# A change to a kernel

A Trainium2 kernel in raw Bass. Each change is traced through the code before it is run; then its result is given, and at the end why.

## The inputs

From the reference program:

~~~python
D_MODEL = 1024
BATCH = 1
SEQ = 256
DEPTH = 1
RET_HEADS = 8
RET_HEAD_DIM = 128
RET_WIDTH = RET_HEADS * RET_HEAD_DIM
RET_CHUNK = 128
ROPE_BASE = 10000.0
GN_EPS = 1e-5
POOL_WINDOWS = (2, 4, 8, 16)
POOL_GROUPS = len(POOL_WINDOWS)
POOL_WIDTH = D_MODEL
POOL_GROUP = POOL_WIDTH // POOL_GROUPS
N_BRANCHES = 2
IN_WIDTH = 4 * RET_WIDTH + POOL_WIDTH + N_BRANCHES * D_MODEL
N_EXPERTS = 32
TOP_K = 4
D_FF = D_MODEL
SWIGLU_ALPHA = 1.702
SWIGLU_LIMIT = 7.0
EXPERT_BLOCK = 128
PLE_DIM = 256
RMS_EPS = 1e-6
kernel_name = "hybrid_retention_pool_moe_block"
_drawn_inputs = setup_inputs
def setup_inputs(seed: int = 0) -> dict:
    key = jax.random.key(seed)
    ks = jax.random.split(key, 24)
    f32 = jnp.float32
    nrm = lambda k, shape, scale: jax.random.normal(k, shape, f32) * scale
    L = DEPTH
    return {
        "x": nrm(ks[0], (BATCH, SEQ, D_MODEL), 1.0),
        "p": nrm(ks[1], (DEPTH, BATCH, SEQ, PLE_DIM), 1.0),
        "positions": jnp.broadcast_to(jnp.arange(SEQ, dtype=jnp.int32)[None], (BATCH, SEQ)),
        "g_mix_norm": 1.0 + nrm(ks[2], (L, D_MODEL), 0.05),
        "w_in": nrm(ks[3], (L, D_MODEL, IN_WIDTH), D_MODEL ** -0.5),
        "g_ret_norm": 1.0 + nrm(ks[4], (L, RET_WIDTH), 0.05),
        "w_pool": nrm(ks[5], (L, POOL_GROUPS, POOL_GROUP, POOL_GROUP), POOL_GROUP ** -0.5),
        "pool_scale": 1.0 + nrm(ks[6], (L, POOL_WIDTH), 0.05),
        "w_branch": nrm(ks[7], (L, N_BRANCHES, RET_WIDTH, D_MODEL), RET_WIDTH ** -0.5),
        "w_out": nrm(ks[8], (L, D_MODEL, D_MODEL), D_MODEL ** -0.5),
        "g_ffn_norm": 1.0 + nrm(ks[9], (L, D_MODEL), 0.05),
        "w_router": nrm(ks[10], (L, D_MODEL, N_EXPERTS), D_MODEL ** -0.5),
        "b_router": nrm(ks[11], (L, N_EXPERTS), 0.01),
        "w_gate_up": nrm(ks[12], (L, N_EXPERTS, D_MODEL, 2 * D_FF), D_MODEL ** -0.5),
        "b_gate_up": nrm(ks[13], (L, N_EXPERTS, 2 * D_FF), 0.01),
        "w_down": nrm(ks[14], (L, N_EXPERTS, D_FF, D_MODEL), D_FF ** -0.5),
        "b_down": nrm(ks[15], (L, N_EXPERTS, D_MODEL), 0.01),
        "g_ple_norm": 1.0 + nrm(ks[16], (L, D_MODEL), 0.05),
        "w_ple_gate": nrm(ks[17], (L, D_MODEL, D_MODEL), D_MODEL ** -0.5),
        "w_ple_proj": nrm(ks[18], (L, PLE_DIM, D_MODEL), PLE_DIM ** -0.5),
        "g_final": 1.0 + nrm(ks[19], (D_MODEL,), 0.05),
    }
def setup_inputs(seed=0):
    import zlib
    import numpy as np
    out = dict(_drawn_inputs(seed))
    spreads = {}
    factors = {'b_gate_up': 8.0, 'b_down': 8.0, 'g_ple_norm': 7.371}
    for name, (base, spread) in spreads.items():
        noise = np.random.default_rng([zlib.crc32(name.encode()), seed]).standard_normal(out[name].shape)
        drawn = base * np.exp(spread * noise) if base else spread * noise
        out[name] = __import__('jax').numpy.asarray(drawn.astype(out[name].dtype))
    for name, factor in factors.items():
        out[name] = (out[name] * factor).astype(out[name].dtype)
    return out
~~~

## The kernel

This version passes the check below. Parts that the changes do not touch are left out, as marked.

~~~python
from contextlib import ExitStack
import concourse.bass as bass
from concourse import mybir
F32 = mybir.dt.float32
F32R = mybir.dt.float32r
I32 = mybir.dt.int32
ALU = mybir.AluOpType
ACT = mybir.ActivationFunctionType
AX = mybir.AxisListType
P = 128
SEQ, D = 256, 1024
TILES = SEQ // P
KD = D // P
HEADS = 8
N_EXPERTS, TOP_K = 32, 4
WINDOWS = (2, 4, 8, 16)
BLOCK = 64
BLOCKS_MAX = SEQ // BLOCK
RMS_EPS, GN_EPS = 1e-6, 1e-5
LIMIT, ALPHA = 7.0, 1.702
BIG = 3.0e38
TWO_PI_HI, TWO_PI_MID = 6.28125, 0.0019350051879882812
TWO_PI_LO = 6.283185307179586 - TWO_PI_HI - TWO_PI_MID
# ... lines 24 to 29 stand in the diff
POOL_CHUNK = 2 * POOL_AFTER
BRANCH, OUT = len(COLUMN_BLOCKS), len(COLUMN_BLOCKS) + 4
MIXER_BLOCKS = OUT + 2
MIXER_CHUNKS = 2 * MIXER_BLOCKS + 1
PARTS = 4
PIECE = 2 * N
PIECES = 6
PAIRS = N_EXPERTS // 2
UNITS = 2
UP_ROWS, DOWN_ROWS = 1, 2
UPS, DOWNS = 2 * KD // UNITS, KD // UNITS
PER_TURN = UPS + DOWNS
PLACES = SLOTS // UNITS
FINE = 2 * KD
# ... lines 44 to 47 left out
BIGS = (PAIRS - 1) * PER_TURN + DOWNS
ALL_USED = FINE + BIGS
ROUTE_TURN, BIAS_TURN, EMBED_TURN, DRAIN_TURN = 7, 8, 9, 12
PLE_BLOCK = MIXER_BLOCKS
PROJ_UNIT, P_UNIT = 18, 19
PLE_RAW = (4, 5, 16, 17)
LAST_DOWN = (0, 1, 2, 3, 12, 13, 14, 15)
# ... lines 55 to 102 left out
def ahead(block):
    return min(PARTS * (block + 1) + PIECES, PARTS * MIXER_BLOCKS)
# ... lines 105 to 115 left out
G_MIX, G_RET, G_POOL, G_FFN, G_PLE = (KD * i for i in range(5))
# ... lines 117 to 143 left out
def build(nc, t):
    ctx = ExitStack()
    with ctx:
        def sem(name):
            return ctx.enter_context(nc.semaphore(name))
        def sb(name, shape, over=None, before=0):
            views = []
            if over:
                with ExitStack() as freed:
                    if before:
                        freed.enter_context(nc.sbuf_tensor(name + "_before", [P, before], F32))
                    for n, part in over:
                        views.append(freed.enter_context(nc.sbuf_tensor(n, part, F32R)))
            return [ctx.enter_context(nc.sbuf_tensor(name, shape, F32))] + views
# ... lines 158 to 163 left out
        B = {i: sb(f"B{i}", [P, 2048])[0] for i in (0, 1)}
        for unit, which in enumerate(MIXER_BUFFERS, MIXER_SLOTS + PIECES):
            B[which] = ring[:, unit, :]
        hT = B["hT"].rearrange("p (k s) -> p k s", k=KD)
        const, = sb("const", [P, N_CONST])
        vecs, = sb("vecs", [P, VEC_COLUMNS])
        small, = sb("small", [P, 64])
        late, = sb("late", [P, 2 * D])
        bias_split = ctx.enter_context(nc.sbuf_tensor("bias_split", [P, 2 * D], F32R))
# ... lines 173 to 177 left out
        tail_parts = (over_0, over_1)
        ps = ctx.enter_context(nc.psum_tensor("ps", [P, 8, N], F32))
# ... lines 180 to 182 left out
        def rows(buf, width=D):
            return buf[:, 0:TILES * width].rearrange("p (t n) -> p t n", t=TILES)
        def cols(buf):
            return buf[:, :].rearrange("p (k s) -> p k s", k=KD)
        q, ret = rows(B[0]), rows(B[0])
        k = rows(B[1])
        scoresT = B[1][:, D:2 * D].rearrange("p (c n) -> p c n", c=TILES)
# ... lines 190 to 207 left out
        scratch = B[8][:, D:2 * D]
        hg = B[0][:, 0:D].rearrange("p (k s) -> p k s", k=KD)
        gate, up, slot_rows = B[0][:, D:2 * D], B[1][:, 0:D], B[1][:, 0:D]
# ... lines 211 to 213 left out
        actT = B[1][:, D:2 * D].rearrange("p (k s) -> p k s", k=KD)
# ... lines 215 to 232 left out
        w_router = piece(KD * N_EXPERTS).rearrange("p (k e) -> p k e", k=KD)
# ... lines 234 to 240 left out
        p_in = ring[:, P_UNIT, 0:TILES * SEQ].rearrange("p (t n) -> p t n", t=TILES)
        w_proj = ring[:, PROJ_UNIT, :].rearrange("p (c n) -> p c n", c=2)
        ple = rows(ring[:, PROJ_UNIT, :])
        b_down = late[0:N_EXPERTS, 0:D]
        g_final = late[:, D:2 * D]
        last_actT = ring[:, P_UNIT, 0:D]
        tail_scratch = ring[:, LAST_DOWN[4], 0:D]
        result = rows(B[0])
# ... lines 249 to 254 stand in the diff
        bias_loaded, bias_hi, bias_ready = map(sem, ("bias_loaded", "bias_hi", "bias_ready"))
        router_loaded, late_loaded = sem("router_loaded"), sem("late_loaded")
        p_loaded, proj_loaded, stored = map(sem, ("p_loaded", "proj_loaded", "stored"))
        vec_order = sem("vec_order")
        mixer_loaded = [sem(f"mixer_loaded{i}") for i in range(MIXER_SLOTS)]
        hi_ready, lo_ready = sem("hi_ready"), sem("lo_ready")
        first_hi, first_lo = sem("first_hi"), sem("first_lo")
        piece_used = sem("piece_used")
        hT_hi, ypT_hi, yrT_hi, mT_hi = map(sem, ("hT_hi", "ypT_hi", "yrT_hi", "mT_hi"))
        out_first_tile = sem("out_first_tile")
        pool_projected = sem("pool_projected")
        blank_ready = sem("blank_ready")
# ... lines 267 to 273 stand in the diff
        rotated, qkT_psum, qkT_ready, kz_ready = map(sem, ("rotated", "qkT_psum", "qkT_ready", "kz_ready"))
        ret_psum, scores_ready, kv_ready, ret_read = map(sem, ("ret_psum", "scores_ready", "kv_ready", "ret_read"))
        square_in, squared, sig_g = sem("square_in"), sem("squared"), sem("sig_g")
        pool_psum, mixT_ready, ypT_ready = map(sem, ("pool_psum", "mixT_ready", "ypT_ready"))
        yret_ready, yrT_psum, yrT_ready = map(sem, ("yret_ready", "yrT_psum", "yrT_ready"))
        branch_read, mT_psum, mT_ready, x_ready = map(sem, ("branch_read", "mT_psum", "mT_ready", "x_ready"))
        logits_psum, exp_in, exp_ready = map(sem, ("logits_psum", "exp_in", "exp_ready"))
        mask_ready, comb_ready, route_psum, route_ready = map(sem, ("mask_ready", "comb_ready", "route_psum", "route_ready"))
        bias_psum, bias_read, ple_read = map(sem, ("bias_psum", "bias_read", "ple_read"))
        pT_psum, pT_ready, ple_psum = sem("pT_psum"), sem("pT_ready"), sem("ple_psum")
        gate_sig, out_ready = sem("gate_sig"), sem("out_ready")
        first = ExpertSemaphores(sem, "first")
        more = ExpertSemaphores(sem, "more")
        more.pair_done, more.order = sem("more_pair_done"), sem("more_order")
        used = first.chunk_used
        loaded = [sem(f"loaded{i}") for i in range(PLACES)]
        fine_loaded = mixer_loaded + [sem(f"fine_loaded{i}") for i in range(MIXER_SLOTS, FINE)]
        held_actT = {DRAIN_TURN: ring[:, P_UNIT, D:2 * D], PAIRS - 1: last_actT}
        first_loaded = loaded[0:2]
        half_down = sem("half_down")
        last_rows = sem("last_rows")
        xT_or_gate_loaded = [sem(f"xT_or_gate_loaded{i}") for i in range(PARTS)]
        block = ctx.enter_context(nc.Block())
        def two_banks(b):
            return ps[:, b:b + 2, :].rearrange("p b n -> p (b n)")
        def bank_cols(b, n=KD):
# ... lines 300 to 311 left out
        def is_last_down(s, pair, down):
            return s is first and down and pair == PAIRS - 1
        def chunk_number(pair, q, down):
            turn = pair + 1 if down else pair
            if turn == PAIRS:
                return (PAIRS - 1) * PER_TURN + q
# ... lines 318 to 328 left out
        def up_weights(s, pair, h, c):
            if is_fine(s, pair):
                return fine_place(FINE_UNITS[2 * c + h])
            side = h if s is first else 0
            return place(place_of(s, pair, c, False))[:, side * SLOT:(side + 1) * SLOT]
        def down_weights(s, pair, h, c):
            row = 2 * (c % DOWN_ROWS) + (h if s is first else 0)
            return place(place_of(s, pair, c // DOWN_ROWS, True))[:, row * D:(row + 1) * D]
# ... lines 337 to 344 left out
        def piece_of(p):
            at = PLE_RAW[p // 2 - 2 * PLE_BLOCK] if p >= PARTS * PLE_BLOCK else chunk_of(p) % MIXER_SLOTS
            return ring[:, at, (p % 2) * PIECE:(p % 2 + 1) * PIECE]
        def split_of(p):
            return w_split[:, p % PIECES, :, :]
        def piece_loaded(eng, p):
            if p >= PARTS * PLE_BLOCK:
                eng.wait_ge(xT_or_gate_loaded[p // 2 - 2 * PLE_BLOCK], 32)
# ... lines 353 to 392 left out
        def more_pairs(name, eng, body, skipped, before=None):
# ... lines 394 to 410 left out
        def _(sp):
# ... lines 412 to 421 left out
            def load_first(start, end, signal):
                block = t["mixer"][0].rearrange("p n -> (p n)")[P * start:P * end].rearrange("(p n) -> p n", p=P)
                sp.dma_start(ring[:, 0, start:end], block).then_inc(signal, 16)
# ... lines 425 to 440 left out
            def load_half(pair, q, down):
                g = chunk_number(pair, q, down)
                if g >= len(LATE_PLACES):
                    sp.wait_ge(used, RING.free_at[g])
# ... lines 445 to 447 left out
            def load_two(pair, q, down):
                g = chunk_number(pair, q, down)
                sp.wait_ge(used, RING.free_at[g])
# ... lines 451 to 462 left out
            def load_embedding():
                sp.wait_ge(used, RING.retired[1])
# ... lines 465 to 470 left out
            def wait_for_piece(unit):
                piece = PARTS * MIXER_BLOCKS - 1 - (PARTS * MIXER_BLOCKS - 1 - (unit - MIXER_SLOTS)) % PIECES
                sp.wait_ge(piece_used, piece + 1)
# ... lines 474 to 477 left out
            sp.wait_ge(piece_used, PARTS * (BRANCH + 3))
# ... lines 479 to 501 left out
            def body(j, e, low):
                pair, side = (e >> 1).with_bounds(min_val=0, max_val=PAIRS - 1), (e & 1).with_bounds(min_val=0, max_val=1)
# ... lines 504 to 519 left out
            def load_last_down(c):
                g = chunk_number(PAIRS - 1, c // 2, True)
                sp.wait_ge(used, RING.free_at[g])
                at = RING.place[g]
                to = place(at)[:, c % 2 * 2 * D:(c % 2 + 1) * 2 * D].rearrange("p (h n) -> p h n", h=2)
                signal = late_load[c // 2][0] if c % 2 else loaded[at]
                sp.dma_start(to, t["down"][PAIRS - 1, c // 4, :, c % 4]).then_inc(signal, 16)
            for turn in range(2, PAIRS):
# ... lines 528 to 531 left out
                if turn == DRAIN_TURN:
                    sp.wait_ge(route_ready, 1)
                    more_pairs("sp", sp, body, skipped, before=(used, used_down(first, DRAIN_TURN - 1)))
            for c in range(KD):
                load_last_down(c)
            for at, unit in enumerate(PLE_RAW):
                sp.wait_ge(used, RING.raw_free[at])
                sp.dma_start(ring[:, unit, :], t["mixer"][MIXER_CHUNKS + at]).then_inc(xT_or_gate_loaded[at], 16)
            for i in range(TILES):
                sp.wait_ge(scaled, i + 1)
# ... lines 542 to 544 left out
        @block.tensor
        def _(pe):
            def mm(out, lhsT, rhs, start, stop):
                return pe.matmul(out, lhsT, rhs, start=start, stop=stop, skip_group_check=True)
# ... lines 549 to 555 left out
            def transpose16(src, done, free=None):
                for j in range(KD // 2):
# ... lines 558 to 561 left out
            def products(piece, part, i, parts, n_bank):
                hi, lo = parts
                split = split_of(piece)
                out, tokens = ps[:, n_bank + i, :], slice(i * P, (i + 1) * P)
                for kk in range(2):
                    c, columns = 2 * part + kk, slice(kk * N, (kk + 1) * N)
                    mm(out, hi[:, c, tokens], split[:, 0, columns], c == 0, False)
                    mm(out, hi[:, c, tokens], split[:, 1, columns], False, False)
                    last = mm(out, lo[:, c, tokens], split[:, 0, columns], False, c == KD - 1)
                return last
            def project(block, parts, n_bank, ready=None, which=range(PARTS)):
                for part in which:
                    if ready:
                        pe.wait_ge(*ready(part))
                    pe.wait_ge(lo_ready, PARTS * block + part + 1)
                    products(PARTS * block + part, part, 0, parts, n_bank)
                    products(PARTS * block + part, part, 1, parts, n_bank).then_inc(piece_used, 1)
            def first_products():
                hi, lo = hT_parts
                split = split_of(0)
                for c in range(2):
                    columns = slice(c * N, (c + 1) * N)
                    tokens = [slice(i * P, (i + 1) * P) for i in range(TILES)]
# ... lines 585 to 589 left out
                    for i in range(TILES):
                        mm(ps[:, i, :], hi[:, c, tokens[i]], split[:, 0, columns], c == 0, False)
# ... lines 592 to 595 left out
                    for i in range(TILES):
                        mm(ps[:, i, :], hi[:, c, tokens[i]], split[:, 1, columns], False, False)
                    pe.wait_ge(hT_ready, c + 1)
                    for i in range(TILES):
                        last = mm(ps[:, i, :], lo[:, c, tokens[i]], split[:, 0, columns], False, False)
                last.then_inc(piece_used, 1)
            def project_by_tile(block, parts, n_bank, first_done):
                for part in range(PARTS):
# ... lines 604 to 611 stand in the diff
                    mm(ps[:, n, :], sel[0:2 * N_EXPERTS, :], bias_all[:, n * N:(n + 1) * N], True, False)
            pe.wait_ge(blank_ready, 1)
            for _ in range(WARM_UP):
                mm(ps[:, 6, 0:P], blank, blank, True, True)
            def column_block(j):
                if j >= 2:
                    pe.wait_ge(*block_read(j - 2))
                if j == 0:
                    first_products()
                    project(j, hT_parts, 0, lambda part: (hT_ready, 2 * part + 2), range(1, PARTS))
                else:
                    project(j, hT_parts, 2 * (j % 2))
            def scores(g):
# ... lines 625 to 630 left out
                for c in range(TILES):
                    for i in range(4):
                        h = 4 * g + i
                        last = mm(ps[:, 4 + c, i * P:(i + 1) * P], kT[:, h, c * P:(c + 1) * P],
# ... lines 635 to 638 left out
                for i in range(4):
                    h = 4 * g + i
                    last = mm(ps[:, 6, i * P:(i + 1) * P], k[:, 0, h * P:(h + 1) * P],
                              v[:, 0, h * P:(h + 1) * P], True, True)
                last.then_inc(ret_psum, 1)
            def inner(g):
                pe.wait_ge(scores_ready, 2 * g + 2)
                for c in range(TILES):
                    for i in range(4):
                        h = 4 * g + i
                        last = mm(ps[:, 4 + c, i * P:(i + 1) * P], scoresT[:, c, i * P:(i + 1) * P],
# ... lines 650 to 652 left out
                for i in range(4):
                    h = 4 * g + i
                    last = mm(ps[:, 7, i * P:(i + 1) * P], qT[:, h, P:2 * P], kv[:, i * P:(i + 1) * P], True, True)
                last.then_inc(ret_psum, 1)
            def pool_mix():
                pe.wait_ge(ret_read, 2)
                for j in range(4):
                    for kk in range(2):
# ... lines 661 to 664 left out
                        mm(out[:, 0:P], uc[0], const[:, m:m + P], True, True)
                        mm(out[:, P:2 * P], uc[0], const[:, m + P:m + 2 * P], True, False)
                        last = mm(out[:, P:2 * P], uc[1], const[:, m + 2 * P:m + 3 * P], False, True)
                    last.then_inc(pool_psum, 1)
            def pool_project():
# ... lines 670 to 672 left out
                for m in range(KD):
                    for kk in range(2):
                        last = mm(ps[:, 4 + m // 2, (m % 2) * SEQ:(m % 2 + 1) * SEQ],
# ... lines 676 to 709 left out
            for unit in range(4):
# ... lines 711 to 714 left out
                if unit == 0:
                    pe.wait_ge(ypT_ready, KD)
# ... lines 717 to 720 left out
            def finish_by_tile(half, n):
# ... lines 722 to 728 left out
                pe.wait_ge(x_ready, TILES)
                for j in range(2):
                    transpose_bank(x, 4 + j, j, xT_psum)
                for part, piece in pieces:
                    products(piece, part, 1, mergedT_parts, 2 * n).then_inc(piece_used, 1)
            for turn in range(4):
# ... lines 735 to 738 left out
                for which in range(2):
# ... lines 740 to 743 left out
                    products(piece, part, 1, mergedT_parts, 2 * n).then_inc(piece_used, 1)
# ... lines 745 to 756 left out
            for i in range(TILES):
                pe.wait_ge(x_ready, TILES + i + 1)
# ... lines 759 to 765 left out
            for c in range(4, KD):
                if c % 2 == 0:
                    pe.wait_ge(hT_ready, KD + c // 2 - 1)
# ... lines 769 to 780 left out
            mm(ps[:, 4, N_EXPERTS:2 * N_EXPERTS], ones, mask[:, 0, :], False, True).then_inc(route_psum, 1)
# ... lines 782 to 828 left out
            def scatter(s, pair):
                pe.wait_ge(s.st_ready, pair + 1)
                pe.wait_ge(s.os_ready, pair + 1)
                for i in range(4):
                    n, tile = i // 2, i % 2
                    mm(ps[:, SUM_BANKS[i], :], scatterT[:, tile * P:(tile + 1) * P],
                       slot_rows[:, n * N:(n + 1) * N], True, True).then_inc(s.scattered, 1)
# ... lines 836 to 870 left out
            def pair_turn(turn, is_first=False):
# ... lines 872 to 885 left out
                if turn == PAIRS - 1:
# ... lines 887 to 894 left out
                lhsT = held_actT[turn - 1].rearrange("p (k s) -> p k s", k=KD) if drained else actT
                down(first, turn - 1, 4, lhsT)
            def late_down(pair, lhsT, chunks, bank):
                for c in chunks:
                    for h in range(2):
                        down_ready(pe, first, pair, h, c)
                    both(first, pair, down_weights, lhsT, c, D, bank, c % DOWN_ROWS == DOWN_ROWS - 1)
# ... lines 902 to 922 left out
            for turn in range(2, PAIRS):
# ... lines 924 to 938 left out
            pe.wait_ge(first.actT_ready, 2 * (PAIRS - 1))
            late_down(PAIRS - 2, actT, range(4), 4)
            act_to_width(first, PAIRS - 1, 6)
            scatter_weights(first, PAIRS - 2)
            late_down(PAIRS - 2, actT, range(4, KD), 4)
            pe.wait_ge(first.actT_ready, 2 * PAIRS)
            scatter(first, PAIRS - 2)
            last_lhsT = last_actT.rearrange("p (k s) -> p k s", k=KD)
            late_down(PAIRS - 1, last_lhsT, range(4), 0)
            scatter_weights(first, PAIRS - 1)
            late_down(PAIRS - 1, last_lhsT, range(4, 6), 0)
            for c in (6, 7):
                down_ready(pe, first, PAIRS - 1, 0, c)
            for n in range(2):
                for c in (6, 7):
                    for h in range(2):
                        last = mm(ps[h * BLOCK:(h + 1) * BLOCK, n, :], last_lhsT[:, c, h * BLOCK:(h + 1) * BLOCK],
                                  down_weights(first, PAIRS - 1, h, c)[:, n * N:(n + 1) * N], False, c == KD - 1)
                        if n and h and c == KD - 1:
                            last.then_inc(used, 1)
                if n == 0:
# ... lines 960 to 966 stand in the diff
                else:
                    pe.wait_ge(first.os_ready, PAIRS)
                mm(ps[:, SUM_BANKS[i], :], scatterT[:, tile * P:(tile + 1) * P],
                   slot_rows[:, n * N:(n + 1) * N], True, True).then_inc(first.scattered, 1)
            def turn_half(n):
# ... lines 972 to 982 stand in the diff
            def step(ins):
                own[0] += 1
                ins.then_inc(mean_square, 1)
                pool.wait_ge(mean_square, own[0])
            def root(dst, src, n, eps):
                step(nc.gpsimd.tensor_scalar(dst, src, 1.0 / n, eps, ALU.mult, ALU.add))
                nc.gpsimd.tensor_tensor(dst, dst, exponent[:, 0:dst.shape[1]], ALU.pow).then_inc(rstd_ready, 1)
            step(nc.gpsimd.memset(exponent, -0.5))
            pool.wait_ge(ss_ready, TILES)
            root(rstd, ss, D, RMS_EPS)
            pool.wait_ge(var_ready, 1)
            root(var, var, P, GN_EPS)
            pool.wait_ge(ss_ready, TILES * 3)
            step(nc.gpsimd.tensor_tensor(ss, ss_half[:, 0, :], ss_half[:, 1, :], ALU.add))
            root(rstd, ss, D, RMS_EPS)
            pool.wait_ge(ss_ready, TILES * 4)
            root(rstd, ss, D, RMS_EPS)
            pool.wait_ge(half_squares, TILES)
            step(nc.gpsimd.tensor_scalar(ss, ss_half[:, 0, :], RMS_EPS, None, ALU.add))
# ... lines 1002 to 1007 stand in the diff
            e = act_eng
            e.dma_start(vecs[:, :], t["vectors"]).then_inc(vec_loaded, 16)
            e.dma_start(xT[:, 0:2, :], t["xT"][0]).then_inc(xT_or_gate_loaded[0], 16)
            e.dma_start(const[:, 0:EARLY], t["const"][:, 0:EARLY]).then_inc(early_loaded, 16)
            e.wait_ge(mean_square, 1)
            nc.scalar.activation(small[:, 14:15], exponent[:, 0:1], ACT.Copy)
            split = [0]
            def split_hi(end):
                for p in range(split[0], end):
                    if p % 2 == 0:
                        piece_loaded(e, p)
                    if p >= PIECES:
                        e.wait_ge(piece_used, p - PIECES + 1)
                    nc.scalar.copy(split_of(p)[:, 0, :], piece_of(p)).then_inc(hi_ready, 1)
                split[0] = max(end, split[0])
            def high(parts, psum, n, g, done, bank=4, blocks=range(KD)):
                for c in blocks:
                    if c % 2 == 0:
                        e.wait_ge(psum, n + c // 2 + 1)
                    nc.scalar.activation(parts[0][:, c, :], ps[:, bank + c // 2, (c % 2) * SEQ:(c % 2 + 1) * SEQ], ACT.Copy,
                                         scale=vecs[:, g + c:g + c + 1]).then_inc(done, 1)
            def high_x(c):
                nc.scalar.activation(hT_parts[0][:, c, :], xT[:, c, :], ACT.Copy,
                                     scale=vecs[:, G_MIX + c:G_MIX + c + 1]).then_inc(hT_hi, 1)
# ... lines 1032 to 1035 left out
            nc.scalar.copy(split_of(0)[:, 0, 0:N], piece_of(0)[:, 0:N]).then_inc(first_hi, 1)
            high_x(1)
            e.wait_ge(first_loaded[1], 16)
            nc.scalar.copy(split_of(0)[:, 0, N:], piece_of(0)[:, N:]).then_inc(hi_ready, 1)
            split[0] = 1
            for part in range(1, PARTS):
# ... lines 1042 to 1046 left out
                split_hi(part + 1)
            split_hi(ahead(-1))
            for i in range(TILES):
# ... lines 1050 to 1052 left out
                nc.scalar.activation(scratch, x[:, i, :], ACT.Square, accum_out=ss[:, i:i + 1]).then_inc(ss_ready, 1)
# ... lines 1054 to 1056 left out
            def copies_qk(n):
                for j in range(4):
                    e.wait_ge(qkT_psum, 4 * n + j + 1)
                    nc.scalar.copy((qT, kT)[n][:, 2 * j:2 * j + 2, :], bank_cols(4 + j, 2)).then_inc(qkT_ready, 1)
            def read_block(j, dst, func):
                n = j % 2
                split_hi(ahead(j))
                e.wait_ge(piece_used, PARTS * (j + 1))
                for i in range(TILES):
                    nc.scalar.activation(dst[:, i, n * N:(n + 1) * N], ps[:, 2 * n + i, :], func,
                                         scale=rstd[:, i:i + 1]).then_inc(read_act, 1)
            def read_kv(g):
                e.wait_ge(ret_psum, 5 * g + 3)
                nc.scalar.copy(kv, ps[:, 6, :]).then_inc(kv_ready, 1)
            for j in range(4):
                split_hi(ahead(j))
# ... lines 1073 to 1080 left out
            nc.scalar.copy(bias_all, bias_raw).then_inc(bias_hi, 1)
# ... lines 1082 to 1088 left out
            def silu_block(j):
                n = j % 2
                split_hi(ahead(j))
                e.wait_ge(piece_used, PARTS * (j + 1))
                for i in range(TILES):
                    nc.scalar.activation(silu_g[:, i, n * N:(n + 1) * N], ps[:, 2 * n + i, :], ACT.Sigmoid,
                                         scale=rstd[:, i:i + 1]).then_inc(sig_g, 1)
# ... lines 1096 to 1102 left out
            nc.scalar.activation(square, ret, ACT.Square).then_inc(squared, 1)
            read_block(10, gates[0], ACT.Sigmoid)
            for j in range(4):
                e.wait_ge(pool_psum, j + 1)
                nc.scalar.copy(mixedT[:, 2 * j:2 * j + 2, :], bank_cols(4 + j, 2)).then_inc(mixT_ready, 1)
            e.dma_start(w_router, t["w_router"][0].rearrange("(k p) n -> p k n", p=P)).then_inc(router_loaded, 16)
            e.dma_start(b_router, t["b_router"].to_broadcast([P, N_EXPERTS])).then_inc(router_loaded, 16)
            read_block(11, gates[0], ACT.Sigmoid)
            high(ypoolT_parts, pool_projected, 0, G_POOL, ypT_hi)
            read_block(12, gates[1], ACT.Sigmoid)
            read_block(13, gates[1], ACT.Sigmoid)
            high(yretT_parts, yrT_psum, 0, G_RET, yrT_hi)
            for j in range(4):
                split_hi(ahead(BRANCH + 2) if j < 2 else ahead(OUT))
                e.wait_ge(mT_psum, j + 1)
                nc.scalar.copy(mergedT_parts[0][:, 2 * j:2 * j + 2, :], bank_cols(4 + j, 2)).then_inc(mT_hi, 1)
            for c in range(4):
                if c % 2 == 0:
                    e.wait_ge(xT_psum, c // 2 + 1)
                nc.scalar.activation(hT[:, c, :], ps[:, 4 + c // 2, (c % 2) * SEQ:(c % 2 + 1) * SEQ], ACT.Copy,
                                     scale=vecs[:, G_FFN + c:G_FFN + c + 1]).then_inc(hT_first, 1)
            for n in range(2):
                for i in range(TILES):
                    e.wait_ge(x_ready, TILES * n + i + 1)
                    if n:
                        e.wait_ge(ss_ready, TILES + i + 1)
                    nc.scalar.activation(gate[:, i * N:(i + 1) * N], x[:, i, n * N:(n + 1) * N], ACT.Square,
                                         accum_out=ss_half[:, n, i:i + 1]).then_inc(ss_ready, 1)
            e.wait_ge(rstd_ready, 3)
            for i in range(TILES):
                nc.scalar.activation(xn[:, i, :], x[:, i, :], ACT.Copy, scale=rstd[:, i:i + 1]).then_inc(xn_ready, 1)
# ... lines 1134 to 1137 left out
            def sigmoid(s, pair):
                e.wait_ge(s.gate_ready, pair + 1)
                nc.scalar.activation(gate, gate, ACT.Sigmoid, scale=ALPHA).then_inc(s.sig_ready, 1)
            def read_actT(s, pair, bank=4):
                for half in range(2):
                    e.wait_ge(s.act_xposed, 2 * pair + half + 1)
                    nc.scalar.copy(B[1][:, D + half * N:D + (half + 1) * N], ps[:, bank + half, :]).then_inc(s.actT_ready, 1)
            def read_down(s, pair, bank=4):
                e.wait_ge(s.chunk_used, used_down(s, pair))
                nc.scalar.copy(slot_rows, two_banks(bank)).then_inc(s.os_ready, 1)
            def hold_actT(pair, bank):
                for half in range(2):
                    e.wait_ge(first.act_xposed, 2 * pair + half + 1)
                    nc.scalar.copy(held_actT[pair][:, half * N:(half + 1) * N], ps[:, bank + half, :]).then_inc(first.actT_ready, 1)
            def pair_turn(turn):
# ... lines 1153 to 1156 left out
                if turn == PAIRS - 1:
# ... lines 1158 to 1169 left out
            for turn in range(1, PAIRS):
# ... lines 1171 to 1173 left out
                    more_pairs("act", e, body, skipped)
                if turn == 1:
                    e.wait_ge(used, FINE)
                    e.dma_start(b_down, t["b_down"][0]).then_inc(late_loaded, 16)
                    e.dma_start(g_final, t["g_final"].unsqueeze(0).to_broadcast([P, D])).then_inc(late_loaded, 16)
                if turn == EMBED_TURN:
                    e.wait_ge(pT_psum, 1)
                    nc.scalar.copy(pT, bank_cols(3, 2)).then_inc(pT_ready, 1)
# ... lines 1182 to 1187 stand in the diff
                split_hi(PARTS * PLE_BLOCK + part + 3)
            for i in range(TILES):
                if i:
                    e.wait_ge(ss_ready, 3 * TILES + i)
                nc.scalar.activation(tail_scratch, x[:, i, :], ACT.Square, accum_out=ss[:, i:i + 1]).then_inc(ss_ready, 1)
            split_hi(PARTS * PLE_BLOCK + 2 * PARTS)
# ... lines 1194 to 1200 stand in the diff
                                     scale=rstd[:, i:i + 1]).then_inc(gate_sig, 1)
            def square_half(n, i):
                e.wait_ge(x_ready, 2 * TILES + 4 + 2 * n + i + 1)
                if n or i:
                    e.wait_ge(half_squares, 2 * n + i)
                nc.scalar.activation(tail_scratch[:, 0:N], x[:, i, n * N:(n + 1) * N], ACT.Square, scale=D ** -0.5,
                                     accum_out=ss_half[:, n, i:i + 1]).then_inc(half_squares, 1)
            def scale_first(i):
                e.wait_ge(scaled_gain, i + 1)
                e.wait_ge(rstd_ready, 5 + i)
                nc.scalar.activation(result[:, i, 0:N], result[:, i, 0:N], ACT.Copy, scale=rstd[:, i:i + 1]).then_inc(scaled, 1)
            gate_half(0, 0)
# ... lines 1213 to 1222 stand in the diff
            counts_of = {}
            order = [vec_order]
            def step(ins, s=None):
                s = s or order[0]
                c = counts_of.setdefault(id(s), Count())
                ins.then_inc(s, 1)
                c.n += 1
                dve.wait_ge(s, c.value())
# ... lines 1231 to 1236 left out
            split = [0]
            def split_lo(end):
                for p in range(split[0], end):
                    dve.wait_ge(hi_ready, p + 1)
                    hi, lo = split_of(p)[:, 0, :], split_of(p)[:, 1, :]
                    post(ve.tensor_tensor(lo, piece_of(p), hi.bitcast(F32), ALU.subtract), lo_ready)
                split[0] = max(end, split[0])
            def low(parts, g, high, n, done, bank=4, blocks=range(KD)):
                for c in blocks:
                    if c % 2 == 0:
                        dve.wait_ge(high, n + c + 2)
                    post(ve.scalar_tensor_tensor(parts[1][:, c, :], ps[:, bank + c // 2, (c % 2) * SEQ:(c % 2 + 1) * SEQ],
                                                 vecs[:, g + c:g + c + 1], parts[0][:, c, :].bitcast(F32),
                                                 ALU.mult, ALU.subtract), done)
            def low_x(c):
                dve.wait_ge(hT_hi, c + 1)
                post(ve.scalar_tensor_tensor(hT_parts[1][:, c, :], xT[:, c, :], vecs[:, G_MIX + c:G_MIX + c + 1],
                                             hT_parts[0][:, c, :].bitcast(F32), ALU.mult, ALU.subtract), hT_ready)
            def rotary_angles():
                step(ve.tensor_copy(pos, pos_int))
                dve.wait_ge(early_loaded, 16)
                step(ve.tensor_tensor(cos, const[:, INVF:INVF + 64].unsqueeze(1).to_broadcast([P, TILES, 64]), across(pos, 64), ALU.mult))
                step(ve.tensor_scalar(nsin, cos, 1.0 / 6.283185307179586, ROUND, ALU.mult, ALU.add))
                step(ve.tensor_scalar(nsin, nsin, ROUND, None, ALU.subtract))
                step(ve.scalar_tensor_tensor(angle, nsin, -TWO_PI_HI, cos, ALU.mult, ALU.add))
                step(ve.scalar_tensor_tensor(angle, nsin, -TWO_PI_MID, angle, ALU.mult, ALU.add))
                step(ve.scalar_tensor_tensor(angle, nsin, -TWO_PI_LO, angle, ALU.mult, ALU.add))
                step(ve.tensor_scalar(angle, angle, 3.1415925, -3.1415925, ALU.min, ALU.max))
                step(ve.scalar_tensor_tensor(turns, angle, -1.0, angle, ALU.mult, ALU.min))
                step(ve.tensor_scalar(turns, turns, 1.5707963267948966, None, ALU.add), angles_ready)
            def rotary_tables():
                dve.wait_ge(sin_ready, 2)
                dve.wait_ge(rstd_ready, 1)
                step(ve.tensor_tensor(both_tables, both_tables,
                                      rstd.unsqueeze(1).unsqueeze(3).to_broadcast([P, 2, TILES, 64]), ALU.mult))
                step(ve.tensor_scalar(nsin, sin, -1.0, None, ALU.mult))
            for c, after, done in ((0, first_hi, first_lo), (1, hi_ready, lo_ready)):
                columns = slice(c * N, (c + 1) * N)
                low_x(c)
                dve.wait_ge(after, 1)
                post(ve.tensor_tensor(split_of(0)[:, 1, columns], piece_of(0)[:, columns],
                                      split_of(0)[:, 0, columns].bitcast(F32), ALU.subtract), done)
            split[0] = 1
            for part in range(1, PARTS):
# ... lines 1281 to 1290 left out
            for j in range(4):
# ... lines 1292 to 1295 left out
                dve.wait_ge(piece_used, PARTS * (j + 1))
                for i in range(TILES):
                    src = heads4(ps[:, 2 * n + i, :])
                    step(ve.tensor_tensor(rot_a.rearrange("p (h f) -> p h f", f=64),
                                          ps[:, 2 * n + i, :].rearrange("p (h f) -> p h f", f=64),
                                          per_head(cos[:, i, :], 8), ALU.mult))
                    step(ve.tensor_tensor(heads4(rot_b)[:, :, 0, :], src[:, :, 1, :], per_head(nsin[:, i, :], 4), ALU.mult))
                    step(ve.tensor_tensor(heads4(rot_b)[:, :, 1, :], src[:, :, 0, :], per_head(sin[:, i, :], 4), ALU.mult), read_dve)
# ... lines 1304 to 1361 left out
            for unit in range(4):
                n, is_a = unit // 2, unit % 2
                split_lo(ahead(BRANCH + unit))
                dve.wait_ge(piece_used, PARTS * (BRANCH + unit + 1))
# ... lines 1366 to 1381 left out
            for n in range(2):
                for i in range(TILES):
                    if n and i == 0:
                        dve.wait_ge(out_first_tile, 1)
                    else:
                        dve.wait_ge(piece_used, PARTS * OUT + 6 + 2 * n)
# ... lines 1388 to 1461 left out
            def finish_activation(s, pair):
                dve.wait_ge(s.sig_ready, pair + 1)
                for half in range(2):
                    columns = slice(half * N, (half + 1) * N)
# ... lines 1466 to 1472 left out
            def accumulate(s, pair, which=range(4)):
                for i in which:
                    dve.wait_ge(s.scattered, 4 * pair + i + 1)
                    n, tile = i // 2, i % 2
                    z = x[:, tile, n * N:(n + 1) * N]
                    step(ve.tensor_tensor(z, z, ps[:, SUM_BANKS[i], :], ALU.add), s.acc_done)
# ... lines 1479 to 1482 left out
            def pair_turn(turn, is_first=False):
                prepares = turn not in (DRAIN_TURN, PAIRS - 1)
                if not is_first and turn != DRAIN_TURN + 1:
                    read_weights(first, turn - 2)
                    accumulate(first, turn - 2)
# ... lines 1488 to 1496 left out
            def read_ple():
                for i in range(4):
# ... lines 1499 to 1501 left out
                    step(ve.tensor_copy(ple[:, tile, n * N:(n + 1) * N], ps[:, i, :]), ple_read)
            def add_output_bias():
                for i in range(4):
# ... lines 1505 to 1507 left out
                    step(ve.tensor_tensor(z, z, ps[:, i, :], ALU.add), bias_read)
# ... lines 1509 to 1523 left out
            def body(j, e, low):
# ... lines 1525 to 1533 left out
                accumulate(more, j)
# ... lines 1535 to 1541 left out
            for turn in range(2, PAIRS):
# ... lines 1543 to 1548 left out
                    read_ple()
                if turn == DRAIN_TURN:
                    read_weights(first, turn - 1)
                    accumulate(first, turn - 1)
                    order[0] = more.order
                    more_pairs("dve", dve, body, skipped)
                    order[0] = vec_order
                    prepare(turn + 1)
            read_weights(first, PAIRS - 2)
# ... lines 1558 to 1568 stand in the diff
            own(x_ready).n += 4
            split_lo(PARTS * PLE_BLOCK + 2)
            for part in range(1, PARTS):
# ... lines 1572 to 1592 stand in the diff
    r = np.arange(P)
    c[:, IDENT:IDENT + P] = np.eye(P)
    c[:, INVF:INVF + 64] = np.power(np.float32(10000.0), -(np.arange(64, dtype=np.float32) / np.float32(64)))
    c[:, TRI:TRI + P] = r[:, None] < r[None, :]
    c[:, ONES:ONES + P] = 1.0
    c[:, IOTA:EYE] = np.arange(1, EYE - IOTA + 1)
    scale = float(P) ** -0.5
    log_gamma = np.log1p(-np.exp2(-5.0 - np.arange(HEADS)))
    for h in range(HEADS):
        d = r[None, :] - r[:, None]
        c[:, DMAT + h * P:DMAT + (h + 1) * P] = np.where(d >= 0, np.exp(log_gamma[h] * np.maximum(d, 0)) * scale, 0)
        c[:, ZETA + h] = np.exp(log_gamma[h] * (P - 1 - r)) * scale
# ... lines 1605 to 1614 left out
def vectors(inputs):
# ... lines 1616 to 1619 left out
    for i, name in enumerate(("g_mix_norm", "g_ret_norm", "pool_scale", "g_ffn_norm", "g_ple_norm")):
        words[:, KD * i:KD * (i + 1)] = words_of(name).reshape(KD, P).T
    words[:, POSITIONS:] = np.asarray(inputs["positions"][0], np.int32).reshape(TILES, P).T
    return words.view(np.float32)
def chunks(inputs):
    import numpy as np
    def halves(w, columns):
        block = w.reshape(2, KD // 2, P, -1)[:, :, :, columns]
        return [half.transpose(1, 0, 2).reshape(P, SLOT) for half in block]
    w_in, w_branch, w_out, w_gate = (np.asarray(inputs[n][0]) for n in ("w_in", "w_branch", "w_out", "w_ple_gate"))
    made = []
    for j, cb in enumerate(COLUMN_BLOCKS):
        if j == POOL_AFTER:
            made.append(np.asarray(inputs["w_pool"][0]).reshape(KD, P, SEQ).transpose(1, 0, 2).reshape(P, SLOT))
        made += halves(w_in, slice(cb * N, (cb + 1) * N))
    width = [slice(n * N, (n + 1) * N) for n in range(2)]
# ... lines 1636 to 1642 left out
    first = made[0]
# ... lines 1644 to 1646 left out
def by_pairs(w, rows):
    import numpy as np
    w = np.asarray(w).reshape(PAIRS, 2, KD // rows, rows, P, -1)
    return np.ascontiguousarray(w.transpose(0, 2, 4, 3, 1, 5))
def kernel(**inputs):
# ... lines 1652 to 1657 left out
    arrays["in_xT"] = np.ascontiguousarray(inputs["x"][0].T.reshape(PARTS, 2, P, SEQ).transpose(0, 2, 1, 3))
# ... lines 1659 to 1661 left out
    tensors["y"] = nc.dram_tensor("out_y", (1, SEQ, D), F32, kind="ExternalOutput").ap()
    build(nc, tensors)
    return run_bass_kernel_spmd(nc, [arrays], core_ids=[0]).results[0]["out_y"]
~~~

## The check

Each version is built for the chip and then run in the instruction-level simulator with its race detector on. The run must end, and the outputs must be finite and agree with the reference within bounds. A version can fail by a data race, a semaphore race, a deadlock, NaN or inf, wrong values, a read of memory that it has not written, or a refusal by the build. The simulator fills memory that was never written with NaN and refuses most reads of bytes that still belong to an earlier tile. The race detector takes semaphore waits and drains, with what follows from them, as order. Queue order serves between TensorE's matmuls and transposes, except in the row-tile case below; on another engine it does not order a compute instruction's write after an earlier compute instruction's read, whatever the distance. It also counts as data races, when nothing orders them, two engines on one PSUM bank and 32-partition quadrant, reads included; two matmuls from different row tiles of one tiling mode into one bank and quadrant; and two Pool instructions in which different Q7 cores both read or both write the same 16 partitions, the cores being counted from each operand's start partition. A wait on an engine's compute instruction covers its earlier compute instructions. Most reads of SBUF or PSUM bytes last written under another tensor's name are refused, padding included.

## Change 1, to the kernel above

~~~diff
--- before.py
+++ after.py
@@ -24,6 +24,7 @@
 ROUND = 12582912.0
 SLOTS, SLOT = 20, 2048
 N = 512
+QUARTER = N // 2
 COLUMN_BLOCKS = [0, 1, 2, 3, 4, 5, 8, 9, 6, 7, 10, 11, 12, 13]
 POOL_AFTER = 12
 MIXER_SLOTS = 6
@@ -249,6 +250,7 @@
         ple_gate = B[1][:, :].rearrange("p (h t n) -> p h t n", h=2, t=TILES)
         pos, ss, rstd, neg, tot = (small[:, 2 * i:2 * i + 2] for i in range(5))
         ss_half = small[:, 10:10 + 2 * TILES].rearrange("p (n t) -> p n t", n=2)
+        ss_side = small[:, 15:16]
         mean, var, exponent = (small[:, i:i + 16] for i in (16, 32, 48))
         x_loaded = [sem(f"x_loaded{i}") for i in range(TILES)]
         vec_loaded, early_loaded, const_loaded = map(sem, ("vec_loaded", "early_loaded", "const_loaded"))
@@ -267,7 +269,7 @@
         angles_ready, sin_ready = sem("angles_ready"), sem("sin_ready")
         ss_ready, xn_ready, xT_psum, hT_ready = map(sem, ("ss_ready", "xn_ready", "xT_psum", "hT_ready"))
         hT_first, logitT_psum, logitT_ready = map(sem, ("hT_first", "logitT_psum", "logitT_ready"))
-        gate_first_tile, half_squares, scaled = map(sem, ("gate_first_tile", "half_squares", "scaled"))
+        gate_part, half_squares, scaled = map(sem, ("gate_part", "half_squares", "scaled"))
         scaled_gain = sem("scaled_gain")
         var_ready, mean_square, rstd_ready = sem("var_ready"), sem("mean_square"), sem("rstd_ready")
         read_dve, read_act = sem("read_dve"), sem("read_act")
@@ -604,8 +606,17 @@
                     pe.wait_ge(lo_ready, PARTS * block + part + 1)
                     last = products(PARTS * block + part, part, 0, parts, n_bank)
                 last.then_inc(first_done, 1)
-                for part in range(PARTS):
-                    products(PARTS * block + part, part, 1, parts, n_bank).then_inc(piece_used, 1)
+                hi, lo = parts
+                tokens = slice(P, 2 * P)
+                for side in range(2):
+                    out = ps[:, n_bank + 1, side * QUARTER:(side + 1) * QUARTER]
+                    for c in range(KD):
+                        split = split_of(PARTS * block + c // 2)
+                        columns = slice((c % 2) * N + side * QUARTER, (c % 2) * N + (side + 1) * QUARTER)
+                        mm(out, hi[:, c, tokens], split[:, 0, columns], c == 0, False)
+                        mm(out, hi[:, c, tokens], split[:, 1, columns], False, False)
+                        last = mm(out, lo[:, c, tokens], split[:, 0, columns], False, c == KD - 1)
+                    last.then_inc(first_done, 1)
             def up_bias(s, pair, banks=range(4)):
                 pe.wait_ge(s.sel_ready, pair + 1)
                 for n in banks:
@@ -960,7 +971,7 @@
                     last.then_inc(half_down, 1)
             pe.wait_ge(first.acc_done, 4 * (PAIRS - 1))
             pe.wait_ge(first.st_ready, PAIRS)
-            for i in range(4):
+            def scatter_last(i):
                 n, tile = i // 2, i % 2
                 if n:
                     pe.wait_ge(last_rows, 1)
@@ -972,11 +983,14 @@
                 pe.wait_ge(first.acc_done, 4 * (PAIRS - 1) + 2 * n + 2)
                 for j in (2 * n, 2 * n + 1):
                     transpose_bank(x, j, j, xT_psum)
+            for i in range(3):
+                scatter_last(i)
             turn_half(0)
+            scatter_last(3)
             project(PLE_BLOCK, tail_parts, 4, lambda part: (hT_ready, KD + 2 + 2 * part + 2), range(1))
             turn_half(1)
             project(PLE_BLOCK, tail_parts, 4, lambda part: (hT_ready, KD + 2 + 2 * part + 2), range(1, PARTS))
-            project_by_tile(PLE_BLOCK + 1, tail_parts, 6, gate_first_tile)
+            project_by_tile(PLE_BLOCK + 1, tail_parts, 6, gate_part)
         @block.gpsimd
         def _(pool):
             own = [0]
@@ -1002,6 +1016,9 @@
             for i in range(TILES):
                 pool.wait_ge(half_squares, TILES + i + 1)
                 step(nc.gpsimd.tensor_tensor(ss[:, i:i + 1], ss[:, i:i + 1], ss_half[:, 1, i:i + 1], ALU.add))
+                if i:
+                    pool.wait_ge(half_squares, 2 * TILES + 1)
+                    step(nc.gpsimd.tensor_tensor(ss[:, i:i + 1], ss[:, i:i + 1], ss_side, ALU.add))
                 nc.gpsimd.tensor_tensor(rstd[:, i:i + 1], ss[:, i:i + 1], exponent[:, 0:1], ALU.pow).then_inc(rstd_ready, 1)
         @block.scalar
         def _(act_eng):
@@ -1182,6 +1199,9 @@
             e.wait_ge(half_down, 1)
             nc.scalar.copy(slot_rows[:, 0:N], ps[:, 0, :]).then_inc(first.os_ready, 1)
             e.wait_ge(used, ALL_USED - DOWNS)
+            split_hi(PARTS * PLE_BLOCK + 1)
+            e.wait_ge(used, ALL_USED)
+            nc.scalar.copy(slot_rows[:, N:], ps[:, 1, :]).then_inc(last_rows, 1)
             split_hi(PARTS * PLE_BLOCK + 2)
             for part in range(PARTS):
                 high(tail_parts, xT_psum, 4, G_PLE, hT_hi, 0, (2 * part, 2 * part + 1))
@@ -1194,7 +1214,7 @@
             e.wait_ge(rstd_ready, 4)
             def gate_half(n, i):
                 if n and i == 0:
-                    e.wait_ge(gate_first_tile, 1)
+                    e.wait_ge(gate_part, 1)
                 else:
                     e.wait_ge(piece_used, PARTS * (PLE_BLOCK + n + 1))
                 nc.scalar.activation(ple_gate[:, n, i, :], ps[:, 4 + 2 * n + i, :], ACT.Sigmoid,
@@ -1213,10 +1233,24 @@
             gate_half(0, 1)
             square_half(0, 0)
             square_half(0, 1)
-            for i in range(TILES):
-                gate_half(1, i)
-                square_half(1, i)
-                scale_first(i)
+            def gate_side(side):
+                columns = slice(side * QUARTER, (side + 1) * QUARTER)
+                e.wait_ge(gate_part, 2 + side)
+                nc.scalar.activation(ple_gate[:, 1, 1, columns], ps[:, 7, columns], ACT.Sigmoid,
+                                     scale=rstd[:, 1:2]).then_inc(gate_sig, 1)
+            def square_side(side):
+                e.wait_ge(x_ready, 2 * TILES + 4 + 4 + side)
+                e.wait_ge(half_squares, 3 + side)
+                nc.scalar.activation(tail_scratch[:, 0:QUARTER], x[:, 1, N + side * QUARTER:N + (side + 1) * QUARTER], ACT.Square,
+                                     scale=D ** -0.5, accum_out=(ss_half[:, 1, 1:2], ss_side)[side]).then_inc(half_squares, 1)
+            gate_half(1, 0)
+            square_half(1, 0)
+            gate_side(0)
+            scale_first(0)
+            square_side(0)
+            gate_side(1)
+            square_side(1)
+            scale_first(1)
         @block.vector
         def _(dve):
             ve = nc.vector
@@ -1558,11 +1592,8 @@
             make_weighted(first, (N_EXPERTS - 2, N_EXPERTS - 1))
             accumulate(first, PAIRS - 2)
             read_weights(first, PAIRS - 1)
-            dve.wait_ge(used, ALL_USED)
-            step(ve.tensor_copy(slot_rows[:, N:], ps[:, 1, :]), last_rows)
-            accumulate(first, PAIRS - 1, (0, 1))
             split_lo(PARTS * PLE_BLOCK + 1)
-            accumulate(first, PAIRS - 1, (2,))
+            accumulate(first, PAIRS - 1, (0, 1, 2))
             low(tail_parts, G_PLE, hT_hi, KD, hT_ready, 0, (0, 1))
             accumulate(first, PAIRS - 1, (3,))
             dve.sem_inc(x_ready, 4)
@@ -1572,21 +1603,25 @@
                 low(tail_parts, G_PLE, hT_hi, KD, hT_ready, 0, (2 * part, 2 * part + 1))
                 split_lo(PARTS * PLE_BLOCK + part + 2)
             split_lo(PARTS * PLE_BLOCK + 2 * PARTS)
-            def add_embedding(n, i):
-                dve.wait_ge(gate_sig, 2 * n + i + 1)
-                z = x[:, i, n * N:(n + 1) * N]
-                g = ple_gate[:, n, i, :]
-                step(ve.tensor_tensor(g, g, ple[:, i, n * N:(n + 1) * N], ALU.mult))
+            def add_embedding(n, i, start=0, end=N):
+                dve.wait_ge(gate_sig, 2 * n + i + 1 + start // QUARTER)
+                z = x[:, i, n * N + start:n * N + end]
+                g = ple_gate[:, n, i, start:end]
+                step(ve.tensor_tensor(g, g, ple[:, i, n * N + start:n * N + end], ALU.mult))
                 step(ve.tensor_tensor(z, z, g, ALU.add), x_ready)
             for i in range(TILES):
                 add_embedding(0, i)
             for i in range(TILES):
                 post(ve.tensor_tensor(result[:, i, 0:N], x[:, i, 0:N], g_final[:, 0:N], ALU.mult), scaled_gain)
-            for i in range(TILES):
-                add_embedding(1, i)
+            def scale_second(i):
                 dve.wait_ge(rstd_ready, 5 + i)
                 post(ve.scalar_tensor_tensor(result[:, i, N:2 * N], x[:, i, N:2 * N], rstd[:, i:i + 1], g_final[:, N:2 * N],
                                              ALU.mult, ALU.mult), out_ready)
+            add_embedding(1, 0)
+            add_embedding(1, 1, 0, QUARTER)
+            scale_second(0)
+            add_embedding(1, 1, QUARTER, N)
+            scale_second(1)
 def constants():
     import numpy as np
     c = np.zeros((P, N_CONST), np.float32)
~~~

### Trace

**Step 1. The diff, hunk by hunk.**
- `QUARTER = N // 2` is 256.
- `ss_side = small[:, 15:16]` is a new one-column view in `small`.
- `gate_first_tile` is renamed `gate_part`.
- `project_by_tile`: tile 1 now runs as two column halves of bank `n_bank + 1`. Each half increments `first_done`, and the four `piece_used` increments are gone.
- Last scatter: the loop becomes `scatter_last(i)`. The order is 0, 1, 2, `turn_half(0)`, then 3.
- Pool: for i = 1, a further wait and an add of `ss_side`.
- ACT: `split_hi(PARTS * PLE_BLOCK + 1)` comes first, then a wait on `used`, then a copy of bank 1 to `slot_rows[:, N:]` that increments `last_rows`.
- ACT: `gate_side` and `square_side` replace `gate_half(1, 1)` and `square_half(1, 1)`.
- DVE: the bank 1 copy is dropped, accumulates (0, 1, 2) are grouped, and `add_embedding` gains a column range.

**Step 2. `ss_side`.** `small` has 64 columns. The five pairs take 0–9, `ss_half` takes 10–13, column 14 is the dummy activation's output, and `mean` starts at 16. Column 15 belongs to none of the printed views. Its writer is `square_side(1)`, through `accum_out`. Its reader is Pool, behind `pool.wait_ge(half_squares, 2 * TILES + 1)`, which is 5. The increments are two from `square_half(0, *)`, one from `square_half(1, 0)`, and one each from `square_side(0)` and `square_side(1)`: five in all. Pool's i = 1 first waits for 4, by which time `ss_half[:, 1, 1:2]` is written. The two Pool adds into `ss[:, 1:2]` are separated by `step`, which waits on `mean_square`. This is closed by that wait for 5.

**Step 3. Does any wait still need the removed `piece_used` increments?** With p0 = `PARTS * PLE_BLOCK`, the first gate block raises the count to p0 + 4. `split_hi` up to piece p0 + 7 waits for p0 + 2. `gate_half(0, i)` waits for p0 + 4. `gate_half(1, 0)` takes the `gate_part` branch, and `gate_half(1, 1)` is no longer called. No printed wait asks for p0 + 8. Pieces p0 + 4 to p0 + 7 occupy four different places of six in `w_split`, so all four are still intact when tile 1 walks c = 0..7.

**Step 4. Arithmetic of the split tile.** For side 0, `out` is `ps[:, 7, 0:256]`. At c = 0 the columns are 0:256 of piece p0 + 4; at c = 5 they are 512:768 of piece p0 + 6; at c = 7 they are 512:768 of piece p0 + 7. For side 1, `out` is `ps[:, 7, 256:512]`, and the piece columns shift by 256. Weights and outputs match. Side 1 starts with `c == 0`, which clears the written-bits of all of bank 7 (the Trainium skill's page on PSUM says that the region is the whole bank in the quadrants written). By then side 0 has accumulated its last product, and only bits are cleared, so the sums of side 0 stand.

**Step 5. Bank 7 while side 1 runs.** After side 0, PE executes `last.then_inc(first_done, 1)`, taking `gate_part` from 1 to 2. It goes straight on to side 1: 8 × 3 = 24 matmuls into `ps[:, 7, 256:512]`, with no wait in the loop. ACT's `gate_side(0)` has `e.wait_ge(gate_part, 2 + side)`, here 2, and then reads `ps[:, 7, columns]` with columns 0:256. Is that read ordered against side 1?

The read is ordered after side 0 only. Side 1's completion raises `gate_part` to 3, for which `gate_side(0)` does not wait. In the other direction, PE waits on nothing that ACT raises after this read. So ACT's read of bank 7 and PE's writes of bank 7 are unordered.

The columns differ, but the matmul has 128 output rows (`tokens = slice(P, 2 * P)`) and the activation reads all 128 partitions, so all four quadrants coincide. The Trainium skill's PSUM page says that two engines on one bank and quadrant collide even at disjoint columns, and that PSUM must be guarded by bank and quadrant. The check counts exactly this as a data race.

**Step 6. Can some other chain delay ACT past side 1?** Before `gate_side(0)`, ACT runs `gate_half(1, 0)` and `square_half(1, 0)`. The latter needs `x_ready` from DVE's `add_embedding(1, 0)`. That chain begins at `gate_part` 1, the end of tile 0, and contains no event from side 1. It may take time, but it establishes no order. The next read, `gate_side(1)`, waits for 3 and is clean.

**Step 7. The reordered scatter: is there a cycle?** `scatter_last(2)` waits for `last_rows`, raised by the ACT copy after `used` reaches `ALL_USED`. That count comes from the last down product, which precedes the scatters on PE. The `split_hi` ahead of the copy handles piece p0 alone; its load depends on `RING.raw_free[0]`, whose value is left out. `turn_half(0)` waits for `acc_done` 62, which DVE reaches through accumulates 0 and 1. DVE then takes 2, runs `low` on chunks 0 and 1 after ACT's `high`, and accumulates 3, whose scatter has no wait on that `low`. `turn_half(1)` waits for 64. No cycle appears in the printed lines.

`turn_half(0)` writes banks 0 and 1. ACT's bank 1 read is finished, because `last_rows` was awaited in `scatter_last(2)`. The bank 0 read is covered by `os_ready`, awaited in `scatter_last(0)`. The value of `SUM_BANKS` is left out, so accumulate 3 against its neighbours is not judged.

**Step 8. `slot_rows[:, N:]`, now written by ACT.** Its earlier reader is PE's `scatter(first, PAIRS - 2)`, which precedes the product that completes `ALL_USED`, so the overwrite is ordered. ACT may read PSUM and write SBUF.

**Step 9. Tail counts.** `gate_sig` gets 1, 2, 3, 4, 5. `add_embedding(1, 1, 0, QUARTER)` waits for 2 + 1 + 1 = 4, and the second half for 5. `x_ready` gets five increments after the base `2 * TILES + 4`; `square_half(1, 0)` asks for base + 3, and the sides for base + 4 and base + 5. `scale_second(0)` and `scale_first(0)` need `rstd_ready` 5, which Pool gives after `half_squares` 3. No count is out of reach, and the tail does not hang.

**Step 10. Weighing.** One fault stands: the unordered pair on bank 7, PE's side 1 matmuls against ACT's `gate_side(0)`. It holds on every schedule by semaphore order, and it lies in static code that always runs. The values would be right if accesses to disjoint columns were harmless, and no deadlock or unwritten read was found. The forecast is a data race reported on PSUM bank 7.

Verdict before the run: it fails with a data race (chance of passing: 4 in 100).

### Result

The version failed with a data race.

~~~text
PsumBankConflict: PSUM bank conflict (core 0): Activation READ(ps) and the earlier PE WRITE(ps) both use PSUM bank 7, partitions 0-31, and nothing orders them: the earlier instruction is PE instruction #3397 and engine Activation is only synchronized with PE instructions through #3378.
Prior Instruction I-5097 :  PE Matmult out=[dt.float32@ps_set+3840:[[4096, 128], [1, 256]]] in=[dt.float32r@w_split_set+6400:[[12288, 128], [1, 256]], dt.float32r@over_0_set+1664:[[2048, 128], [1, 128]]] start_tensor_calc=False stop_tensor_calc=False tile_size=(128, 128) tile_position=(0, 0) 
Current Instruction I-5806 : ACT Activation wait:S[gate_part]>=2 out=[dt.float32@B1_set+1536:[[2048, 128], [1, 256]]] in=[dt.float32@ps_set+3584:[[4096, 128], [1, 256]], 0, dt.float32@small_set+5:[[64, 128], [1, 1]], 0] func=ActivationFunctionType.Sigmoid  update:S[gate_sig]++1
~~~

## Trying a fix

Step 5 found this: PE #3397, writing `ps_set+3840` (bank 7, column 256), is side 1's nineteenth matmul after #3378, side 0's last, all that `gate_part` 2 orders for ACT's read at `ps_set+3584`. Side 1 needs its own bank; bank 0 is drained, and overlap stays.

~~~diff
--- before.py
+++ after.py
@@ -610,5 +610,5 @@
                 tokens = slice(P, 2 * P)
                 for side in range(2):
-                    out = ps[:, n_bank + 1, side * QUARTER:(side + 1) * QUARTER]
+                    out = ps[:, (n_bank + 1, 0)[side], side * QUARTER:(side + 1) * QUARTER]
                     for c in range(KD):
                         split = split_of(PARTS * block + c // 2)
@@ -1237,5 +1237,5 @@
                 columns = slice(side * QUARTER, (side + 1) * QUARTER)
                 e.wait_ge(gate_part, 2 + side)
-                nc.scalar.activation(ple_gate[:, 1, 1, columns], ps[:, 7, columns], ACT.Sigmoid,
+                nc.scalar.activation(ple_gate[:, 1, 1, columns], ps[:, (7, 0)[side], columns], ACT.Sigmoid,
                                      scale=rstd[:, 1:2]).then_inc(gate_sig, 1)
             def square_side(side):
~~~

`gate_side(0)` reads bank 7 while PE writes only bank 0. Before that, `project` awaited `hT_ready` `KD + 10`, after DVE's `low` and ACT's `high` reads of banks 0 to 3. `gate_side(1)` waits for `gate_part` 3. No count changes. Bank 0 gains a group with its own `c == 0` start. The left-out `SUM_BANKS` and any later fault that the stop hid remain the risk; a pass is likely. Chance of passing: 90 in 100.

The patched version passed the check.

The pass confirms that with side 1 in bank 0 no reported conflict remains, and that no later fault was hidden in the simulator; the patched version was not run on a chip. The patch cures the fault: writer and reader change banks together, and no wait is added or overlap given up. It occupies bank 0 once more, whose safety rests on the `hT_ready` wait for `KD + 10`. The worry about `SUM_BANKS` did not come true.

## Why change 1 failed

The rule is the check's: two engines on one PSUM bank and 32-partition quadrant, reads included, need an order between them.

In the passing kernel `gate_half(1, 1)` waited on `piece_used` for all four products of tile 1, so ACT read bank 7 after PE's last write to it.

A run on a chip would be harmed if the two overlap: the Trainium skill's PSUM page measures `PSUM_COLLISION` and mostly wrong reads, disjoint columns included. The failing version on a chip: not run.

The trace in hindsight. Step 5 decided it, and step 6 rightly found no other chain that orders the pair. Step 7 rests partly on left-out values, `SUM_BANKS` and `RING.raw_free`, and says so. The patched version's pass settles, for the simulator, what step 7 left open about the reordered scatter, and agrees with the tail counts of step 9, since the scatter and the tail's waits stand there unchanged.

To carry over. When a matmul output is split so that a reader may start on the first part early, check that the parts still being written lie in another PSUM bank or quadrant, or that a wait orders the read against those writes; disjoint columns of one bank do not separate the engines.
